# A change to a kernel

A Trainium2 kernel in raw Bass. Each change is traced through the code before it is run; then its result is given, and at the end why.

## The inputs

From the reference program:

~~~python
D_MODEL = 1024
BATCH = 1
SEQ = 1024
DEPTH = 1
DEC_BATCH = 8
DEC_SEQ = 8
PAST_LEN = 1024
PAGE_SIZE = 128
SB_HEADS = 8
SB_HEAD_DIM = 64
SB_WIDTH = SB_HEADS * SB_HEAD_DIM
SB_BLOCK = 128
SB_BIAS_INIT = -6.0
GLA_HEADS = 4
GLA_KEY_DIM = 64
GLA_VAL_DIM = 128
GLA_QK_WIDTH = GLA_HEADS * GLA_KEY_DIM
GLA_V_WIDTH = GLA_HEADS * GLA_VAL_DIM
GLA_GATE_RANK = 16
GLA_GATE_TEMP = 16.0
GLA_CHUNK = 16
MIX_WIDTH = SB_WIDTH + GLA_V_WIDTH
D_FF = 4 * D_MODEL
NORM_EPS = 1e-6
IN_SPLITS = (SB_WIDTH, SB_WIDTH, SB_WIDTH, GLA_QK_WIDTH, GLA_QK_WIDTH, GLA_V_WIDTH, GLA_V_WIDTH, GLA_GATE_RANK)
IN_WIDTH = 3 * SB_WIDTH + 2 * GLA_QK_WIDTH + 2 * GLA_V_WIDTH + GLA_GATE_RANK
kernel_name = "stickbreak_gla_hybrid_step"
_drawn_inputs = setup_inputs
def setup_inputs(seed: int = 0) -> dict:
    key = jax.random.key(seed)
    ks = jax.random.split(key, 24)
    n_pages = PAST_LEN // PAGE_SIZE
    n_used = DEC_BATCH * n_pages
    n_phys = n_used + max(1, n_used // 4)
    f32 = jnp.float32
    nrm = lambda k, s, sc: jax.random.normal(k, s, f32) * sc
    perm = jax.random.permutation(ks[7], n_phys)[:n_used].astype(jnp.int32)
    return {
        "x_prompt": nrm(ks[0], (BATCH, SEQ, D_MODEL), 1.0),
        "x_sample": nrm(ks[1], (DEC_BATCH, DEC_SEQ, D_MODEL), 1.0),
        "c_prompt": nrm(ks[2], (BATCH, D_MODEL), 1.0),
        "c_sample": nrm(ks[3], (DEC_BATCH, D_MODEL), 1.0),
        "cache_k": nrm(ks[4], (DEPTH, n_phys, PAGE_SIZE, SB_HEADS, SB_HEAD_DIM), 1.0),
        "cache_v": nrm(ks[5], (DEPTH, n_phys, PAGE_SIZE, SB_HEADS, SB_HEAD_DIM), 1.0),
        "state_gla": nrm(ks[6], (DEPTH, DEC_BATCH, GLA_HEADS, GLA_KEY_DIM, GLA_VAL_DIM), 0.3),
        "page_table": perm.reshape(DEC_BATCH, n_pages),
        "w_ada": nrm(ks[8], (DEPTH, D_MODEL, 6 * D_MODEL), 0.5 * D_MODEL ** -0.5),
        "b_ada": nrm(ks[9], (DEPTH, 6 * D_MODEL), 0.01),
        "g_mix": 1.0 + nrm(ks[10], (DEPTH, D_MODEL), 0.02),
        "w_in": nrm(ks[11], (DEPTH, D_MODEL, IN_WIDTH), D_MODEL ** -0.5),
        "b_sb": SB_BIAS_INIT + nrm(ks[20], (DEPTH, SB_HEADS), 0.5),
        "w_gla_gate": nrm(ks[12], (DEPTH, GLA_GATE_RANK, GLA_QK_WIDTH), GLA_GATE_RANK ** -0.5),
        "b_gla_gate": nrm(ks[13], (DEPTH, GLA_QK_WIDTH), 0.01),
        "g_gla_out": 1.0 + nrm(ks[14], (DEPTH, GLA_VAL_DIM), 0.02),
        "w_out": nrm(ks[15], (DEPTH, MIX_WIDTH, D_MODEL), MIX_WIDTH ** -0.5),
        "g_ffn": 1.0 + nrm(ks[16], (DEPTH, D_MODEL), 0.02),
        "w_up": nrm(ks[17], (DEPTH, D_MODEL, D_FF), D_MODEL ** -0.5),
        "w_down": nrm(ks[18], (DEPTH, D_FF, D_MODEL), D_FF ** -0.5),
        "g_final": 1.0 + nrm(ks[19], (D_MODEL,), 0.02),
    }
def setup_inputs(seed=0):
    import zlib
    import numpy as np
    out = dict(_drawn_inputs(seed))
    spreads = {}
    factors = {'cache_k': 3.261,
     'b_sb': 7.384,
     'b_gla_gate': 8.0,
     'g_gla_out': 26.539,
     'g_ffn': 6.151,
     'g_final': 7.956}
    for name, (base, spread) in spreads.items():
        noise = np.random.default_rng([zlib.crc32(name.encode()), seed]).standard_normal(out[name].shape)
        drawn = base * np.exp(spread * noise) if base else spread * noise
        out[name] = __import__('jax').numpy.asarray(drawn.astype(out[name].dtype))
    for name, factor in factors.items():
        out[name] = (out[name] * factor).astype(out[name].dtype)
    return out
~~~

## The kernel

This version passes the check below. Parts that the changes do not touch are left out, as marked.

~~~python
from contextlib import ExitStack, contextmanager
import concourse.bass as bass
from concourse import mybir
F32 = mybir.dt.float32
F32R = mybir.dt.float32r
BF16 = mybir.dt.bfloat16
ALU = mybir.AluOpType
ACT = mybir.ActivationFunctionType
P = 128
D = 1024
KD = D // P
TP = 1024
NSEQ, NEW = 8, 8
TS = NSEQ * NEW
T = TP + TS
NT = TP // P
# ... lines 17 to 20 left out
GH, GK, GV = 4, 64, 128
# ... lines 22 to 31 left out
SUB = 32
# ... lines 33 to 42 left out
class Program:
# ... lines 44 to 62 left out
    def sb(self, name, shape, dt=F32, ctx=None):
        made = (ctx or self.ctx).enter_context(self.nc.sbuf_tensor(name, shape, dt))
        size = 1
        for n in shape[1:]:
            size *= n
        self.offsets[name] = self.nc.sbuf_base - 4 * size
# ... lines 69 to 71 left out
    def over(self, name, size, dt, tensor, at=0):
        offset = self.offsets[self.names[id(tensor)]] + 4 * at
        return self.nc.alloc_sbuf_tensor_at(name, [P, size], dt, offset=offset)[:]
    def sem(self, name):
        return self.nc.alloc_semaphore(name=name)
    @contextmanager
    def part(self):
        before = self.nc.snapshot_sems()
# ... lines 80 to 84 left out
def seq_row(a, n=NSEQ, w=NEW):
    return a.rearrange("p (s o) -> p s o", o=1).to_broadcast([P, n, w])
# ... lines 87 to 91 left out
class Panels:
# ... lines 93 to 104 left out
    def first_lo(self, pool):
        pool.wait_ge(self.hi_done, 1)
        pool.tensor_tensor(self.lo[0][:], self.raw[0][:], self.hi[0][:], ALU.subtract).then_inc(self.lo_done, 1)
# ... lines 108 to 118 left out
def add_bias(dve, g, bank, c0, tile, n):
    bias = g.vecT[:, VEC_B + tile:VEC_B + tile + n].rearrange("p (m o) -> p m o", o=1).to_broadcast([P, n, NMOD])
    src = bank[:, c0:c0 + n * NMOD].rearrange("p (m r) -> p m r", m=n)
    return dve.tensor_tensor(g.modT[:, tile:tile + n, :], src, bias, ALU.add)
def scale_gain(dve, g, mul, part, at):
    gain = g.vecT[:, at:at + KD].rearrange("p (k o) -> p k o", o=1).to_broadcast([P, KD, NMOD])
    return dve.scalar_tensor_tensor(out=mul[:], in0=g.modT[:, part * KD:(part + 1) * KD, :], scalar=1.0, in1=gain,
                                    op0=ALU.add, op1=ALU.mult)
class FirstNorm:
# ... lines 128 to 179 left out
    def normed(self, dve, i):
        n = P if i < 8 else TS
        dve.wait_ge(self.s_rstd, self.at(i))
        dve.tensor_scalar(self.x[i][0:n], self.x[i][0:n], self.ss[0:n, i:i + 1], None, ALU.mult).then_inc(self.s_xn, 1)
# ... lines 184 to 211 left out
    def low(self, dve, u):
# ... lines 213 to 220 left out
        if self.on_dve(u):
            at_least(dve, self.s_lo, u - 2)
            dve.tensor_scalar(t, self.bank(u)[:, 0:w], g.mul1[:, k, 0:1], g.mod(SH1, k), ALU.mult, ALU.add).then_inc(self.s_td, 1)
# ... lines 224 to 226 left out
        dve.tensor_tensor(g.op_lo[:, k, cols], t, g.op_hi[:, k, cols], ALU.subtract).then_inc(self.s_lo, 1)
    def samples(self, dve, u):
        g = self.g
        rows = lambda a: a.rearrange("p k (s o) -> p k s o", o=1).to_broadcast([P, KD, NSEQ, NEW])
# ... lines 231 to 234 left out
        dve.tensor_tensor(seqs, self.bank(u).rearrange("p (k s t) -> p k s t", k=KD, s=NSEQ), rows(g.mul1[:, :, 1:NMOD]),
                          ALU.mult).then_inc(self.s_dt, 1)
# ... lines 237 to 241 left out
        dve.tensor_tensor(lo, xsn, hi, ALU.subtract).then_inc(self.s_lo, 1)
def stage_start(g, w_in, n1):
    nc, io = g.nc, g.io
    NCH = 2 * D // 512
    with ExitStack() as ctx:
# ... lines 247 to 270 left out
        with nc.Block() as block:
# ... lines 272 to 326 left out
            def _(dve):
# ... lines 328 to 336 left out
                dve.tensor_tensor(g.cT[:, :, 0:NMOD], cx[:], spare[:], ALU.mult).then_inc(s_silu, 1)
# ... lines 338 to 389 left out
def stage_project_in(g, w, hT_hi, hT_lo, n1, vst):
# ... lines 391 to 395 left out
    N9 = NT + 1
# ... lines 397 to 400 left out
    groups += [(p, tt, 0) for p in range(V0, NP) for tt in range(N9)]
# ... lines 402 to 406 left out
    GATE_AT = NF + N9
# ... lines 408 to 411 left out
    with ExitStack() as ctx:
        stg = [g.sb(f"in_stage{i}", [P, T], ctx=ctx) for i in range(4)]
        knat = g.sb("in_k", [P, N9, SB], ctx=ctx)
# ... lines 415 to 417 left out
        nx, bc = (free[:, i * 2 * T:(i + 1) * 2 * T].rearrange("p (m t) -> p m t", m=2) for i in range(2))
# ... lines 419 to 438 left out
        with nc.Block() as block:
            @block.sync
            def _(sp):
# ... lines 442 to 444 left out
                def store_tokens(dst_p, dst_s, src, stored=s_vo):
                    sp.dma_start(dst_p.rearrange("(n p) c -> p n c", p=P), src[:, 0:NT, :]).then_inc(stored, 16)
                    sp.dma_start(dst_s, src[0:TS, NT, :]).then_inc(stored, 16)
                sp.dma_start(wg[:], io["w_gla_gate"][0]).then_inc(s_wg, 16)
                for p in range(NP):
# ... lines 450 to 456 left out
                    if p == V0:
                        sp.wait_ge(s_kc[0], NU // 2)
                        sp.wait_ge(s_kc[1], NU // 2)
                        sp.dma_start(io["k_prompt"].rearrange("l b (n p) h d -> p (l b n) (h d)", p=P), knat[:, 0:NT, :]).then_inc(s_ko, 16)
                        sp.dma_start(io["k_sample"].rearrange("l s t h d -> (l s t) (h d)"), knat[0:TS, NT, :]).then_inc(s_ko, 16)
# ... lines 462 to 469 left out
                sp.dma_start(g.logdecay, bc).then_inc(s_go, 16)
# ... lines 471 to 478 left out
            def _(pool):
                for p in range(1, NP):
# ... lines 481 to 489 left out
                    pool.tensor_tensor(w.lo[p % 2][:, :, 0:n], w.raw[p % 2][:, :, 0:n], w.hi[p % 2][:, :, 0:n],
                                       ALU.subtract).then_inc(w.lo_done, 1)
            @block.tensor
            def _(pe):
# ... lines 494 to 496 left out
                def turn(u):
# ... lines 498 to 502 left out
                    for i in range(4 * b, min(4 * b + 4, N9)):
                        m = P if i < NT else TS
                        last = pe.transpose(g.bank[NB + u % 2][0:m, (i - 4 * b) * P:(i - 4 * b + 1) * P], stg[f % 4][:, i * P:i * P + m], g.ident[:])
                    last.then_inc(s_kt, 1)
                for j, (p, m, c) in enumerate(groups):
# ... lines 508 to 513 left out
                    for k in range(KD):
# ... lines 515 to 523 left out
                        else:
                            n = P if m < NT else TS
# ... lines 526 to 545 left out
            def evacuate(eng, copy, mine):
                def k_turn(u):
# ... lines 548 to 553 left out
                    else:
                        copy(knat[0:TS, NT, c0:c0 + P], src[0:TS, 0:P]).then_inc(s_kc[mine], 1)
                def group(j):
# ... lines 557 to 567 left out
                    else:
                        n = P if m < NT else TS
# ... lines 570 to 572 left out
            def in_order(mine, group, k_turn, extra, unit, stats, gate):
                for j in range(len(groups)):
                    extra(j)
                    gate(j - GATE_AT)
# ... lines 577 to 586 left out
            def _(dve):
# ... lines 588 to 591 left out
                def gate(u):
                    if u == -1:
                        dve.tensor_scalar(negb[:], g.vecT[:, 16:18], -1.0, None, ALU.mult).then_inc(s_gd, 1)
                    if u == 10:
                        dve.wait_ge(s_ga, 9)
                        dve.scalar_tensor_tensor(out=flat(nx), in0=flat(nx), scalar=0.0, in1=flat(bc), op0=ALU.max,
                                                 op1=ALU.add).then_inc(s_gd, 1)
                    if u in (12, 14):
                        m = (u - 12) // 2
                        dve.wait_ge(s_rs, 3)
                        dve.wait_ge(s_gd, 2)
                        dve.tensor_tensor_scan(bc[:, m, :], reset[:], nx[:, m, :], 0.0, ALU.mult, ALU.add).then_inc(s_gd, 1)
                in_order(1, group, k_turn, lambda j: None, lambda u: n1.low(dve, u), lambda i: n1.normed(dve, i), gate)
            @block.scalar
            def _(act):
# ... lines 607 to 620 left out
                def gate(u):
                    if 0 <= u - 1 < len(GATES):
                        m, c = GATES[u - 1]
                        t0, tw = CHUNKS[c]
                        if u == 1:
                            act.wait_ge(s_ko, 32)
                            act.wait_ge(s_gd, 1)
                        act.wait_ge(s_gp, u)
                        act.activation(nx[:, m, t0:t0 + tw], g.bank[NB + (u - 1) % 2][:, 0:tw], ACT.Identity, scale=-1.0,
                                       bias=negb[:, m:m + 1]).then_inc(s_ga, 1)
                    if u == 7:
                        act.wait_ge(s_ga, 6)
                        act.activation(bc, nx, ACT.Abs).then_inc(s_ga, 1)
                    if u == 8:
                        act.wait_ge(s_ga, 7)
                        act.activation(bc, bc, ACT.Exp, scale=-1.0).then_inc(s_ga, 1)
                    if u == 9:
                        act.wait_ge(s_ga, 8)
                        act.activation(bc, bc, ACT.Ln, bias=1.0).then_inc(s_ga, 1)
                in_order(0, group, k_turn, split, lambda u: n1.high(act, u), lambda i: n1.stats(act, i), gate)
    return s_vl
class PairOperands:
# ... lines 643 to 660 left out
    def streamed(self, ctx):
# ... lines 662 to 666 left out
        self.v = sb("pa_v", [P, NT, SB])
        self.bias = sb("pa_bias_rows", [P, HEADS, P], F32R)
    def load_bias(self, sp):
        sp.dma_start(self.b[:], self.g.io["b_sb"].to_broadcast([P, HEADS])).then_inc(self.s_b, 16)
# ... lines 671 to 673 left out
    def load_values(self, sp):
        v = self.g.io["v_prompt"].rearrange("l b (n p) h d -> p (l b n) (h d)", p=P)
        for half in (slice(4, NT), slice(0, 4)):
            sp.dma_start(self.v[:, half, :], v[:, half, :]).then_inc(self.s_v, 16)
    def scale(self, pool, p, slot):
        pool.wait_ge(self.loaded[slot], 32 * (p // 2 + 1))
        pool.tensor_scalar(self.q[slot][:], self.q[slot][:], HD ** -0.5, 0.0, ALU.mult, ALU.add).then_inc(self.scaled, 1)
# ... lines 681 to 696 left out
    def bias_rows(self, dve):
# ... lines 698 to 700 left out
        dve.tensor_tensor(self.b[:], self.b[:], self.b_hi[:].bitcast(F32), ALU.subtract).then_inc(self.s_bd, 1)
        dve.wait_ge(self.s_bd, 2)
        dve.wait_ge(self.s_bz, 1)
        for r, src in ((0, self.b_hi[:].bitcast(F32)), (32, self.b[:]), (64, self.b_hi[:].bitcast(F32)), (96, self.b[:])):
            row = src[r:r + 1].rearrange("p (h o) -> p h o", o=1).to_broadcast([1, HEADS, P])
            dve.tensor_copy(self.bias[r:r + 1], row).then_inc(self.s_bd, 1)
def stage_project_gla_and_sample_attention(g, prompt, s_vl):
# ... lines 708 to 712 left out
    with ExitStack() as ctx:
# ... lines 714 to 785 left out
        with nc.Block() as block:
            @block.sync
            def _(sp):
                sp.dma_start(table[:], io["page_table"].rearrange("s (o n) -> o (s n)", o=1)).then_inc(s_tab, 16)
                sp.dma_start(raw[0][:], w_in[:, TILES[0]:TILES[0] + P].rearrange("(k p) c -> p k c", p=P)).then_inc(s_raw[0], 16)
                sp.dma_start(bsb[:], io["b_sb"].to_broadcast([33, HEADS])).then_inc(s_bsb, 16)
# ... lines 792 to 819 left out
            def _(pool):
# ... lines 821 to 841 left out
                def low(i):
                    pool.wait_ge(s_hi, i + 1)
                    pool.tensor_tensor(wlo[i % 2][:], raw[i % 2][:], whi[i % 2][:], ALU.subtract).then_inc(s_lo, 1)
# ... lines 845 to 1022 left out
            def _(dve):
                dve.wait_ge(s_hi, 1)
                dve.tensor_tensor(wlo[0][:], raw[0][:], whi[0][:], ALU.subtract).then_inc(s_lo, 1)
                dve.wait_ge(s_bsb, 16)
                dve.wait_ge(s_c, 7)
                b = bsb[:].rearrange("o (j h q) -> o j h q", j=1, q=1).to_broadcast([33, NPAGE, HEADS, NEW])
# ... lines 1029 to 1031 left out
                dve.tensor_tensor(brow[32:33], b[32:33], brow[32:33], ALU.subtract).then_inc(s_cd, 1)
# ... lines 1033 to 1037 left out
                for h in range(2):
                    rows = slice(h * HD, (h + 1) * HD)
                    src = qnew[rows].rearrange("k p (s q) -> k p s q", s=NSEQ)
                    dve.tensor_scalar(qbd[rows, :, :, h * NEW:(h + 1) * NEW].rearrange("k s p q -> k p s q"), src, HD ** -0.5, None,
                                      ALU.mult).then_inc(s_cd, 1)
# ... lines 1043 to 1058 left out
                def sums(s):
# ... lines 1060 to 1068 left out
                    dve.tensor_tensor(a[:], Z, later[:], ALU.subtract).then_inc(s_x, 1)
# ... lines 1070 to 1102 left out
def stage_prompt_attention(g, ops):
# ... lines 1104 to 1130 left out
    with ExitStack() as ctx:
# ... lines 1132 to 1160 left out
        with g.nc.Block() as block:
# ... lines 1162 to 1281 left out
            def _(dve):
                def softplus(u, h):
# ... lines 1284 to 1294 left out
                    dve.tensor_tensor(ring(sl, NS, u, h), a, ring(sh, NS, u, h), ALU.subtract).then_inc(s_sl, inc)
                def carry_lo(u):
# ... lines 1297 to 1301 left out
                    dve.tensor_tensor(later[m % 2][rows, x:512], C[rows, x:512], later[m % 2][rows, x:512],
                                      ALU.subtract).then_inc(s_e, 1)
                def output(u):
# ... lines 1305 to 1309 left out
                    dve.tensor_tensor(g.op_lo[:, p, cols], O, g.op_hi[:, p, cols], ALU.subtract).then_inc(s_ol, 1)
# ... lines 1311 to 1314 left out
                dve.tensor_tensor(g.op_lo[:, 0:4, TP:T], samples, g.op_hi[:, 0:4, TP:T], ALU.subtract).then_inc(s_so, 1)
# ... lines 1316 to 1326 left out
def stage_gla(g, first, s_first):
    nc, io = g.nc, g.io
    NSUB = P // SUB
    MID = SUB // 2 - 1
    QS = GK ** -0.5
    HALF = slice(0, GK), slice(GK, P)
    with ExitStack() as ctx:
# ... lines 1334 to 1336 left out
        rg = [sb(f"gl_r{i}", [P, GH, P]) for i in range(3)]
        sr2 = sb("gl_silu", [P, 2, GH, P])
        sr = [sr2[:, i] for i in range(2)]
# ... lines 1340 to 1342 left out
        bc = sb("gl_bc", [P, 2, T])
# ... lines 1344 to 1348 left out
        dec = sb("gl_dec", [P, 2, NT + NSEQ])
        ki = [sb(f"gl_ki{i}", [P, 2, NSUB, P]) for i in range(2)]
# ... lines 1351 to 1354 left out
        on = [on2[:, i] for i in range(2)]
        fin2 = sb("gl_fin", [P, 2, GH, P])
        fin = [fin2[:, i] for i in range(2)]
        sq = sb("gl_sq", [P, GH, GV])
        rs = sb("gl_rstd", [P, NT + 1, GH])
        tri = sb("gl_tri", [P, P])
        rowm = sb("gl_rowmask", [TS, NSEQ])
        spare = sb("gl_sample_operands", [P, 2, 1024])
        qm = spare[:, 0].rearrange("k (m s t) -> k m s t", m=2, s=NSEQ)
        colm = spare[:, 1, 0:512].rearrange("k (s t) -> k s t", s=NSEQ)
        kinv = spare[:, 1, 512:640].rearrange("k (m t) -> k m t", m=2)
        qs = spare[:, 1, 640:896].rearrange("k (m h t) -> k m h t", m=2, h=2)
        tri8 = spare[0:TS, 1, 896:960]
        kem = [sb("gl_kem0", [TS, 2 * P]), g.sample_o[0:TS].rearrange("k p s q -> k (p s q)")]
        own = [first[:, 4 * i:4 * i + 4, :] for i in range(2)]
        wa = own + [t[:].rearrange("p a h t -> p (a h t)").rearrange("p (k c) -> p k c", k=4) for t in (pt2, on2, fin2, sr2)]
        wa += [spare[:, i].rearrange("p (k c) -> p k c", k=4) for i in range(2)]
        arow = [sb(f"ada2_rows{i}", [P, 512]) for i in range(2)]
        st = sb("gl_state", [P, GH, GV])
        s0 = sb("gl_s0", [P, NSEQ, GH, GV])
        NADA = 4 * D // 512
        SLOT = [2, 3, 4, 5, 0, 1, 3, 4] + [t % 2 + 3 * (t & 2) for t in range(8, 4 * NADA)]
        BEFORE = [max([u for u in range(t) if SLOT[u] == SLOT[t]], default=-1) for t in range(4 * NADA)]
        s_wa = [g.sem(f"ada2_w{i}_loaded") for i in range(len(wa))]
        s_am = g.sem("ada2_quarter_summed")
        s_ar = g.sem("ada2_rows_copied")
        s_at = g.sem("ada2_rows_transposed")
        s_ae = g.sem("ada2_mod_done")
        s_gin = g.sem("gl_gate_inputs_loaded")
        s_k = g.sem("gl_k_loaded")
        s_q = g.sem("gl_q_loaded")
        s_r = [g.sem(f"gl_r{i}_loaded") for i in range(3)]
        s_s0 = g.sem("gl_s0_loaded")
        s_c = g.sem("gl_constants")
        s_z = g.sem("gl_zeroed")
# ... lines 1390 to 1396 stand in the diff
        s_sc = g.sem("gl_scored")
        s_cl = g.sem("gl_clamped")
        s_pt = g.sem("gl_masked")
        s_oo = g.sem("gl_o")
        s_ds = g.sem("gl_ds")
        s_st = g.sem("gl_state_updated")
        s_sq = g.sem("gl_squares")
        s_rl = g.sem("gl_rstd_ln")
        s_rs = g.sem("gl_rstd_done")
        s_on = g.sem("gl_on_done")
        s_ot = g.sem("gl_on_transposed")
        s_fin = g.sem("gl_fin_done")
        s_fh = g.sem("gl_fin_hi")
        s_fl = g.sem("gl_fin_lo")
        s_out = g.sem("gl_stored")
        s_v = [g.sem(f"gl_v{i}_loaded") for i in range(3)]
        s_vs = g.sem("gl_v_sample_loaded")
        s_eb = g.sem("gl_exp_bc")
        s_qd = g.sem("gl_qdec_done")
        s_se = g.sem("gl_silu_act")
        s_sd = g.sem("gl_silu_exponent")
        s_sm = g.sem("gl_silu_done")
        s_km = g.sem("gl_kem_done")
        s_x = g.sem("gl_sample_dve")
        s_xp = g.sem("gl_sample_pe")
        KT, SC, OB, DS, OT, XP = g.bank[0], g.bank[1:3], g.bank[3:5], g.bank[5], g.bank[6], g.bank[0][:, 2 * P:4 * P]
        ADA = [g.bank[b] for b in (7, 6, 7, 7, 7, 7, 7, 7)]
        N9 = NT + 1
        def tile(i):
            return slice(i * P, i * P + (P if i < NT else TS))
        def nth(n):
            return NT if n == 0 else n - 1
        def size(n):
            return TS if n == 0 else P
        with nc.Block() as block:
            @block.sync
            def _(sp):
                sp.dma_start(bc[:], g.logdecay).then_inc(s_gin, 16)
# ... lines 1435 to 1441 left out
                def load_r(n):
                    if n >= 3:
                        sp.wait_ge(s_fin, n - 2)
                    sp.dma_start(rg[n % 3][:, :, 0:size(n)],
# ... lines 1446 to 1457 left out
                sp.dma_start(vs[:], g.vgnat[tile(NT)]).then_inc(s_vs, 16)
# ... lines 1459 to 1472 left out
                for n in range(N9):
# ... lines 1474 to 1476 left out
                    if n + 2 < NT:
# ... lines 1478 to 1481 left out
                    if 3 <= n + 2 < N9:
                        load_r(n + 2)
                sp.wait_ge(s_am, 4 * NADA)
                sp.dma_start(first[:], io["w_out"][0][:, 0:PANEL].rearrange("(k p) c -> p k c", p=P)).then_inc(s_first, 16)
                sp.wait_ge(s_st, 4 * NT)
                outp = io["state_prompt"][0, 0].rearrange("(m h) k v -> h m k v", h=2)
                for h in range(2):
                    for m in range(2):
                        sp.dma_start(outp[h, m], st[HALF[h], 2 * m + h, :]).then_inc(s_out, 16)
                sp.wait_ge(s_x, 1 + 4 * NSEQ)
                outs = io["state_sample"][0].rearrange("s (m h) k v -> h m k s v", h=2)
                for h in range(2):
                    for m in range(2):
                        sp.dma_start(outs[h, m], s0[HALF[h], :, 2 * m + h, :]).then_inc(s_out, 16)
            @block.gpsimd
            def _(pool):
                pool.memset(s0[:], 0.0).then_inc(s_z, 1)
                pool.memset(st[:], 0.0).then_inc(s_z, 1)
                pool.memset(qi[0][:], 0.0).then_inc(s_z, 1)
                pool.memset(qi[1][:], 0.0).then_inc(s_z, 1)
                pool.memset(qs[:], 0.0).then_inc(s_z, 1)
                pool.memset(tri[:], 1.0).then_inc(s_c, 1)
                pool.memset(tri8[:], 1.0).then_inc(s_c, 1)
                pool.memset(rowm[:], 1.0).then_inc(s_c, 1)
                pool.memset(colm[:], 1.0).then_inc(s_c, 1)
                pool.wait_ge(s_c, 4)
                def keep(out, pattern, base, mult):
                    pool.affine_select(out=out, in_=out, compare_op=ALU.is_ge, fill=0.0, base=base,
                                       pattern=pattern, channel_multiplier=mult).then_inc(s_c, 1)
                keep(tri[:], [[1, P]], 0, -1)
                t8 = tri8.rearrange("k (s q) -> k s q", s=NSEQ)
                keep(t8, [[NEW, NSEQ], [1, NEW]], 0, -1)
                keep(rowm[:], [[-NEW, NSEQ]], 0, 1)
                keep(colm[:], [[-NEW, NSEQ], [1, TS]], 0, 0)
                pool.wait_ge(s_c, 8)
# ... lines 1517 to 1527 stand in the diff
                    act.wait_ge(s_am, 4 * i + 4)
                    at_least(act, s_at, i - 1)
                    act.copy(arow[i % 2][:], ADA[i]).then_inc(s_ar, 1)
                act.wait_ge(s_gin, 16)
                act.activation(dec[:, :, 0:NT], bc[:, :, P - 1:TP:P], ACT.Exp, scale=-GATE)
                act.activation(dec[:, :, NT:], bc[:, :, TP + NEW - 1:T:NEW], ACT.Exp, scale=-GATE).then_inc(s_a, 1)
                act.wait_ge(s_d, 2)
                act.activation(kend[:], kend[:], ACT.Exp, scale=GATE).then_inc(s_a, 1)
                act.wait_ge(s_d, 4)
                act.activation(nx[:, :, 0:TP], nx[:, :, 0:TP], ACT.Exp, scale=-GATE).then_inc(s_a, 1)
                act.activation(kinv[:], bc[:, :, TP:T], ACT.Exp, scale=GATE).then_inc(s_a, 1)
                act.activation(nx[:, :, TP:T], bc[:, :, TP:T], ACT.Exp, scale=-GATE).then_inc(s_a, 1)
                def key_exps(i):
                    if i >= 2:
# ... lines 1542 to 1548 stand in the diff
                    at_least(act, s_ds, n - 2)
                    to = kn[nth(n) % 2] if n else kns
                    act.copy(to[:], KT[0:size(n), 0:2 * P]).then_inc(s_kn, 1)
                def norms(i):
                    rows = size(i)
                    act.wait_ge(s_oo, i + 1)
                    for h in range(GH):
                        act.activation(sq[0:rows, h], OB[i % 2][0:rows, h * GV:(h + 1) * GV], ACT.Square,
                                       accum_out=rs[0:rows, i, h:h + 1]).then_inc(s_sq, 1)
                    act.wait_ge(s_sq, GH * (i + 1))
                    act.activation(rs[0:rows, i], rs[0:rows, i], ACT.Ln, scale=1.0 / GV, bias=g.eps[0:rows, :]).then_inc(s_rl, 1)
                    act.wait_ge(s_rl, i + 1)
                    act.activation(rs[0:rows, i], rs[0:rows, i], ACT.Exp, scale=-0.5).then_inc(s_rs, 1)
                def gate_ln(i):
                    x = sr[i % 2][:, :, 0:size(i)]
                    act.wait_ge(s_r[i % 3], 16 * (i // 3 + 1))
                    if i >= 2:
                        act.wait_ge(s_fin, i - 1)
                    act.activation(x, rg[i % 3][:, :, 0:x.shape[2]], ACT.Abs).then_inc(s_se, 1)
                    act.wait_ge(s_se, 4 * i + 1)
                    act.activation(x, x, ACT.Exp, scale=-1.0).then_inc(s_se, 1)
                    act.wait_ge(s_se, 4 * i + 2)
                    act.activation(x, x, ACT.Ln, bias=1.0).then_inc(s_se, 1)
                def gate_exp(i):
                    x = sr[i % 2][:, :, 0:size(i)]
                    act.wait_ge(s_sd, i + 1)
                    act.activation(x, x, ACT.Exp).then_inc(s_se, 1)
                def fin_hi(n):
                    act.wait_ge(s_fin, n + 1)
                    act.copy(g.op_hi[:, GH:2 * GH, tile(nth(n))], fin[n % 2][:, :, 0:size(n)]).then_inc(s_fh, 1)
                key_exps(0)
                ada_rows(0)
                copy_kn(0)
                for n in range(N9):
                    gate_ln(n)
                    norms(n)
                    if n + 1 < NT:
                        key_exps(n + 1)
                    if n + 1 < N9:
# ... lines 1588 to 1593 left out
                fin_hi(N9 - 1)
            @block.vector
            def _(dve):
                nd = [0]
                def pre(ins):
                    nd[0] += 1
                    ins.then_inc(s_d, 1)
                dve.wait_ge(s_gin, 16)
                for n, w, t0 in ((NT, P, 0), (NSEQ, NEW, TP)):
                    b = bc[:, :, t0:t0 + n * w].rearrange("k m (n w) -> k m n w", w=w)
                    pre(dve.tensor_tensor(kend[:, :, t0:t0 + n * w].rearrange("k m (n w) -> k m n w", w=w), b,
                                          b[:, :, :, w - 1:w].to_broadcast([P, 2, n, w]), ALU.subtract))
                dve.wait_ge(s_q, 16)
                dve.wait_ge(s_k, 16)
                for m in range(2):
                    b = bc[:, m, 0:TP].rearrange("k (n w) -> k n w", w=SUB)
                    pre(dve.tensor_tensor(nx[:, m, 0:TP].rearrange("k (n w) -> k n w", w=SUB), b,
                                          b[:, :, MID:MID + 1].to_broadcast([P, TP // SUB, SUB]), ALU.subtract))
                def ada_mod(i):
                    dve.wait_ge(s_at, i + 1)
                    add_bias(dve, g, ADA[i], 0, 2 * KD + 4 * i, 4).then_inc(s_ae, 1)
                dve.wait_ge(s_a, 2)
                pre(dve.tensor_tensor(kend[:], kend[:], k[:], ALU.mult))
                dve.wait_ge(s_a, 5)
                dve.wait_ge(s_z, 5)
                pre(dve.scalar_tensor_tensor(out=kinv[:], in0=kinv[:], scalar=BIG, in1=k[:, :, TP:T], op0=ALU.min, op1=ALU.mult))
                for h in range(2):
                    pre(dve.scalar_tensor_tensor(out=qs[HALF[h], :, h, :], in0=nx[HALF[h], :, TP:T], scalar=QS,
                                                 in1=q[HALF[h], :, TP:T], op0=ALU.mult, op1=ALU.mult))
                dve.wait_ge(s_d, 8)
                dve.scalar_tensor_tensor(out=nx[:, :, TP:T], in0=nx[:, :, TP:T], scalar=QS, in1=q[:, :, TP:T],
                                         op0=ALU.mult, op1=ALU.mult).then_inc(s_x, 1)
                dve.wait_ge(s_x, 1)
                dve.wait_ge(s_c, 11)
                for m in range(2):
                    pre(dve.tensor_tensor(qm[:, m], nx[:, m, TP:T].rearrange("k (o t) -> k o t", o=1).to_broadcast([P, NSEQ, TS]),
                                          colm[:], ALU.mult))
# ... lines 1631 to 1638 stand in the diff
                def keys(i):
                    for m in range(2):
                        dve.wait_ge(s_E, 2 * i + m + 1)
                        dve.scalar_tensor_tensor(out=ki[i % 2][:, m], in0=ki[i % 2][:, m], scalar=BIG,
                                                 in1=k[:, m:m + 1, tile(i)].to_broadcast([P, NSUB, P]),
                                                 op0=ALU.min, op1=ALU.mult).then_inc(s_ki, 1)
                    if i >= 2:
                        dve.wait_ge(s_oo, i)
                    dve.wait_ge(s_eb, i + 1)
                    dve.scalar_tensor_tensor(out=qdec[i % 2][:], in0=eb[i % 2][:], scalar=QS, in1=q[:, :, tile(i)],
                                             op0=ALU.mult, op1=ALU.mult).then_inc(s_qd, 1)
                    for h in range(2):
                        dve.scalar_tensor_tensor(out=qi[i % 2][HALF[h], :, h, :], in0=nx[HALF[h], :, tile(i)], scalar=QS,
                                                 in1=q[HALF[h], :, tile(i)], op0=ALU.mult, op1=ALU.mult).then_inc(s_qd, 1)
                def scores(i):
                    rows = size(i)
                    s = SC[i % 2][0:rows].rearrange("k (h t) -> k h t", h=GH)[:, :, 0:rows]
                    p = pt[i % 2][0:rows, :, 0:rows]
                    dve.wait_ge(s_sc, i + 1)
                    if i >= 2:
                        dve.wait_ge(s_oo, i - 1)
                    dve.tensor_scalar(p, s, BIG, -BIG, ALU.min, ALU.max).then_inc(s_cl, 1)
                    dve.wait_ge(s_cl, i + 1)
                    mask = (tri[:] if i else tri8).rearrange("k (o t) -> k o t", o=1).to_broadcast([rows, GH, rows])
                    dve.tensor_tensor(p, p, mask, ALU.mult).then_inc(s_pt, 1)
                def normed(i):
                    rows = size(i)
                    dve.wait_ge(s_rs, i + 1)
                    if i == 0:
                        dve.wait_ge(s_am, 8)
                    if i >= 2:
                        dve.wait_ge(s_ot, i - 1)
                    dve.tensor_tensor(on[i % 2][0:rows], OB[i % 2][0:rows].rearrange("t (h v) -> t h v", h=GH),
                                      rs[0:rows, i].rearrange("t (h o) -> t h o", o=1).to_broadcast([rows, GH, GV]),
                                      ALU.mult).then_inc(s_on, 1)
                def gate_exponent(i):
                    w = size(i)
                    x = sr[i % 2][:, :, 0:w]
                    dve.wait_ge(s_se, 4 * i + 3)
                    dve.scalar_tensor_tensor(out=x, in0=rg[i % 3][:, :, 0:w], scalar=0.0, in1=x, op0=ALU.min,
                                             op1=ALU.subtract).then_inc(s_sd, 1)
                def gated(i):
                    w = size(i)
                    dve.wait_ge(s_ot, i + 1)
# ... lines 1683 to 1690 stand in the diff
                                             op1=ALU.mult).then_inc(s_fin, 1)
                def state(i):
                    dve.wait_ge(s_ds, i + 1)
                    at_least(dve, s_st, 4 * i)
                    for h in range(GH):
                        r = HALF[h % 2]
                        dve.scalar_tensor_tensor(out=st[r, h, :], in0=st[r, h, :], scalar=dec[r, h // 2, i:i + 1],
                                                 in1=DS[r, h * GV:(h + 1) * GV], op0=ALU.mult, op1=ALU.add).then_inc(s_st, 1)
                def mask_keys(q_):
                    at_least(dve, s_xp, q_ - 1)
                    dve.wait_ge(s_kn, 1)
                    dve.tensor_scalar(kem[q_ % 2][:, :], kns[:], rowm[:, q_:q_ + 1], None, ALU.mult).then_inc(s_km, 1)
                def sample_state(q_):
                    dve.wait_ge(s_xp, q_ + 1)
                    for h in range(GH):
                        r = HALF[h % 2]
                        c0 = h // 2 * GV
                        dve.scalar_tensor_tensor(out=s0[r, q_, h, :], in0=s0[r, q_, h, :], scalar=dec[r, h // 2, NT + q_:NT + q_ + 1],
                                                 in1=XP[r, c0:c0 + GV], op0=ALU.mult, op1=ALU.add).then_inc(s_x, 1)
                key_distances(0)
                for n in range(N9 + 1):
                    if n > 1:
                        state(n - 2)
                    if n < N9:
                        scores(n)
                    if n > 1:
                        sample_state(n - 2)
                    if n > 0:
                        normed(n - 1)
                    if n == 1:
# ... lines 1721 to 1728 stand in the diff
                        ada_mod(0)
                    elif n + 1 < NADA:
                        ada_mod(n + 1)
                    if n == NADA - 2:
                        scale_gain(dve, g, g.mul2, SC2, KD)
                    if 1 <= n <= NSEQ:
                        mask_keys(n - 1)
                    if n > 0:
                        gated(n - 1)
            @block.tensor
            def _(pe):
                def turn_keys(n):
                    rows = size(n)
                    if n > 0:
                        pe.wait_ge(s_kn, n)
                    for m in range(2):
                        last = pe.transpose(KT[0:rows, m * P:(m + 1) * P], kend[:, m, tile(nth(n))], g.ident[:])
                    last.then_inc(s_kt, 1)
                def score(n):
                    at_least(pe, s_pt, n - 1)
                    if n > 0:
                        i = nth(n)
                        pe.wait_ge(s_qd, 3 * i + 3)
                        out = SC[n % 2][:].rearrange("k (m h t) -> k m h t", m=2, h=2)
                        for m in range(2):
                            for b in range(NSUB):
                                c = slice(b * SUB, (b + 1) * SUB)
                                last = pe.matmul(out[:, m, :, c], ki[i % 2][:, m, b, :], qi[i % 2][:, m, :, c],
                                                 start=True, stop=True)
                    else:
                        out = SC[0][0:TS].rearrange("k (m h t) -> k m h t", m=2, h=2)
                        for m in range(2):
                            last = pe.matmul(out[:, m, :, 0:TS], kinv[:, m, :], qs[:, m], start=True, stop=True)
                    last.then_inc(s_sc, 1)
                def output(n):
                    rows, i = size(n), nth(n)
# ... lines 1765 to 1799 left out
                def turn_out(n):
                    rows = size(n)
# ... lines 1802 to 1816 left out
                def sample_outer(q_):
                    pe.wait_ge(s_km, q_ + 1)
                    pe.wait_ge(s_x, 1 + 4 * q_)
                    pe.wait_ge(s_kn, min(q_ + 3, N9))
# ... lines 1821 to 1834 left out
                for n in range(N9):
# ... lines 1836 to 1842 left out
                    if 0 < n < NT:
# ... lines 1844 to 1855 left out
                turn_out(NT)
    return s_out
class SecondNorm:
# ... lines 1859 to 1880 left out
    def normed(self, dve, j):
# ... lines 1882 to 1889 left out
        if j % 2:
            dve.scalar_tensor_tensor(out=self.xn[j % 4][:, 0:w], in0=g.x1T[:, k, cols], scalar=g.mul2[:, k, 0:1],
                                     in1=self.rb[:, cols], op0=ALU.mult, op1=ALU.mult).then_inc(self.s_xn, 1)
        else:
            dve.tensor_tensor(self.xn[j % 4][:, 0:w], g.x1T[:, k, cols], self.rb[:, cols], ALU.mult).then_inc(self.s_xn, 1)
# ... lines 1895 to 1905 left out
    def low_dve(self, dve, j):
# ... lines 1907 to 1909 left out
        dve.scalar_tensor_tensor(out=g.op_lo[:, k, cols], in0=self.xn[j % 4][:, 0:w], scalar=g.mod(SH2, k),
                                 in1=g.op_hi[:, k, cols], op0=ALU.add, op1=ALU.subtract).then_inc(self.s_lod, 1)
    def low_pool(self, pool, j):
# ... lines 1913 to 1915 left out
        pool.tensor_tensor(g.op_lo[:, k, cols], self.mod[j // 2 % 2][:, 0:w], g.op_hi[:, k, cols], ALU.subtract).then_inc(self.s_lop, 1)
    def samples(self, dve, xsn):
        g = self.g
        rows = lambda a: a.rearrange("p k (s o) -> p k s o", o=1).to_broadcast([P, KD, NSEQ, NEW])
        seqs = xsn.rearrange("p k (s t) -> p k s t", s=NSEQ)
        hi, lo = g.op_hi[:, :, TP:T], g.op_lo[:, :, TP:T]
        rstd = self.rb[:, TP:T].rearrange("p (o t) -> p o t", o=1).to_broadcast([P, KD, TS])
        dve.wait_ge(self.s_rb, 3)
        dve.tensor_tensor(xsn, g.x1T[:, :, TP:T], rstd, ALU.mult).then_inc(self.s_sn, 1)
        dve.wait_ge(self.s_sn, 1)
        dve.tensor_tensor(seqs, seqs, rows(g.mul2[:, :, 1:NMOD]), ALU.mult).then_inc(self.s_sn, 1)
# ... lines 1927 to 1931 left out
        dve.tensor_tensor(lo, xsn, hi, ALU.subtract).then_inc(self.s_sn, 1)
# ... lines 1933 to 1937 left out
def stage_project_out_and_norm(g, w, w_mlp, n2, s_states):
# ... lines 1939 to 1945 left out
    with ExitStack() as ctx:
# ... lines 1947 to 1965 left out
        with nc.Block() as block:
# ... lines 1967 to 1984 left out
            def _(pool):
                def lo(l):
                    pool.wait_ge(w.hi_done, l + 1)
                    pool.tensor_tensor(w.lo[l % 2][:], w.raw[l % 2][:], w.hi[l % 2][:], ALU.subtract).then_inc(w.lo_done, 1)
# ... lines 1989 to 2037 left out
            def _(dve):
                w.first_lo(dve)
                for j, (c, kc) in enumerate(groups):
# ... lines 2041 to 2045 left out
                    if c == 2:
                        t = tmp[kc % 2]
                        dve.tensor_tensor(by_seq(t[:]), by_seq(b[:, pw:tw]), seq_row(g.modT[:, GA1 * KD + kc, 1:NMOD]), ALU.mult).then_inc(s_tm, 1)
# ... lines 2049 to 2051 left out
                    dve.scalar_tensor_tensor(out=out, in0=b[:, 0:pw], scalar=g.mod(GA1, kc), in1=out, op0=ALU.mult,
# ... lines 2053 to 2059 left out
            def _(pe):
                def turn(j):
# ... lines 2062 to 2065 left out
                    for i in range(3):
                        m = P if 3 * c + i < NT else TS
# ... lines 2068 to 2111 left out
def stage_mlp_and_final(g, w, h_hi, h_lo, n2):
# ... lines 2113 to 2126 left out
    with ExitStack() as ctx:
# ... lines 2128 to 2178 left out
        N9 = NT + 1
# ... lines 2180 to 2182 left out
        ss = g.sb("fin_ss", [P, N9, 2], ctx=ctx)
        rs = g.sb("fin_rstd", [P, N9], ctx=ctx)
# ... lines 2185 to 2195 left out
        def fin_bank(t, half):
            return g.bank[half if t == NT else 4 + 2 * (t % 2) + half]
        def fin_rows(t):
            return P if t < NT else TS
# ... lines 2200 to 2239 left out
        def split_lo(eng, i, done):
# ... lines 2241 to 2244 left out
            eng.tensor_tensor(lo, src, hi.bitcast(F32), ALU.subtract).then_inc(done, 1)
        with nc.Block() as block:
            @block.sync
            def _(sp):
# ... lines 2249 to 2294 left out
                for i in range(3, NI + 1):
# ... lines 2296 to 2306 left out
                    if i == NI - 2:
# ... lines 2308 to 2311 left out
                        sp.dma_start(gain, io["g_final"].rearrange("(o d) -> o d", o=1).to_broadcast([P, D])).then_inc(s_g, 16)
                for t in range(N9):
                    n = fin_rows(t)
                    sp.wait_ge(s_y, 2 * t + 2)
                    sp.dma_start(yp[t * P:(t + 1) * P] if t < NT else ys, y[t % 3][0:n]).then_inc(s_out[t % 3], 16)
# ... lines 2317 to 2319 left out
            def _(pool):
                def quadrant(a, k, t):
                    return a[:, k, t * NH:(t + 1) * NH]
                def token_sums(p):
# ... lines 2324 to 2327 left out
                    for x, q in enumerate(SUMMED):
# ... lines 2329 to 2332 left out
                        pool.tensor_tensor(ts[:, nth % NTS], quadrant(aq[p % 2], k0, t0), quadrant(aq[p % 2], k1, t1),
                                           ALU.add if sign > 0 else ALU.subtract).then_inc(s_tm, 1)
# ... lines 2335 to 2337 left out
                def t_lo(i):
                    pool.wait_ge(s_thi, i + 1)
                    pool.tensor_tensor(T_LO[i % 3][:, 0:rows_of(i)], four(T_RAW[i % 3])[:, 0:rows_of(i)], T_HI[i % 3].bitcast(F32)[:, 0:rows_of(i)],
                                       ALU.subtract).then_inc(s_tlo, 1)
# ... lines 2342 to 2344 left out
                for p in range(NPAIR - 1):
                    pool.wait_ge(w.hi_done, p + 2)
                    pool.tensor_tensor(w.lo[(p + 1) % 2][:], w.raw[(p + 1) % 2][:], w.hi[(p + 1) % 2][:], ALU.subtract).then_inc(w.lo_done, 1)
# ... lines 2348 to 2429 left out
            def _(dve):
# ... lines 2431 to 2437 left out
                dve.tensor_scalar(nga[:], g.modT[:, GA2 * KD:(GA2 + 1) * KD, 0:1].rearrange("p k o -> p (k o)"), -1.0, None,
                                  ALU.mult).then_inc(s_cz, 1)
                def weight_sum(i):
# ... lines 2441 to 2447 left out
                    dve.tensor_tensor(s_view(S_RAW[i % 2], i), q[h0, k0][:, 0:pairs(i)], q[h1, k1][:, 0:pairs(i)],
                                      ALU.add if sign > 0 else ALU.subtract).then_inc(s_sum, 1)
# ... lines 2450 to 2452 left out
                def evacuate(i, k):
# ... lines 2454 to 2457 left out
                    for half, t, sign in product(i)[4]:
# ... lines 2459 to 2463 left out
                        gate = g.mod(GA2, kc) if sign > 0 else nga[:, kc:kc + 1]
                        dve.scalar_tensor_tensor(out=out, in0=bank[:, 0:pw], scalar=gate, in1=out, op0=ALU.mult,
                                                 op1=ALU.add).then_inc(s_ad, 1)
                        done += 1
                        if pw < NQ:
                            at_least(dve, s_ad, done - 2)
                            c = csamp[:, kc, :]
                            dve.tensor_tensor(c, c, bank[:, pw:NQ], ALU.add if sign > 0 else ALU.subtract).then_inc(s_ad, 1)
                            done += 1
                def add(n, kc, c, b):
# ... lines 2474 to 2479 left out
                    dve.scalar_tensor_tensor(out=out, in0=b[:, 0:pw], scalar=g.mod(GA2, kc), in1=out, op0=ALU.mult,
                                             op1=ALU.add).then_inc(s_dn, 1)
                def add_samples():
                    rows = g.modT[:, GA2 * KD:(GA2 + 1) * KD, 1:NMOD].rearrange("p k (s o) -> p k s o", o=1).to_broadcast([P, KD, NSEQ, NEW])
                    by_rows = csamp[:].rearrange("p k (s t) -> p k s t", s=NSEQ)
                    dve.wait_ge(s_sa, KD)
                    dve.tensor_tensor(by_rows, by_rows, rows, ALU.mult).then_inc(s_sa, 1)
# ... lines 2487 to 2492 left out
                def scaled(t):
# ... lines 2494 to 2497 left out
                    for half in range(2):
                        cols = slice(half * 512, half * 512 + 512)
                        dve.scalar_tensor_tensor(out=y[t % 3][0:n, cols], in0=fin_bank(t, half)[0:n], scalar=rs[0:n, t:t + 1],
                                                 in1=gain[0:n, cols], op0=ALU.mult, op1=ALU.mult).then_inc(s_y, 1)
                for p in range(NPAIR):
# ... lines 2503 to 2507 left out
                    for i, m, c in up_groups(p):
                        t0, tw = CHUNKS[c]
                        dve.wait_ge(s_re, i + 1)
                        dve.tensor_tensor(aq[p % 2][:, m, t0:t0 + tw], r[i % 3][:, 0:tw], r[i % 3][:, 0:tw], ALU.mult).then_inc(s_sq, 1)
# ... lines 2512 to 2602 left out
def build(nc, io):
    with ExitStack() as ctx:
# ... lines 2605 to 2607 left out
        with ExitStack() as c:
            ops = PairOperands(g, c)
            with g.part():
                with ExitStack() as early:
                    w_in = Panels(g, early, "in")
                    v = [g.sb(f"in_v{i}", [P, NT + 1, SB], ctx=early) for i in range(2)]
# ... lines 2614 to 2653 left out
~~~

## The check

Each version is built for the chip and then run in the instruction-level simulator with its race detector on. The run must end, and the outputs must be finite and agree with the reference within bounds. A version can fail by a data race, a semaphore race, a deadlock, NaN or inf, wrong values, a read of memory that it has not written, or a refusal by the build. The simulator fills memory that was never written with NaN and refuses most reads of bytes that still belong to an earlier tile. The race detector takes semaphore waits and drains, with what follows from them, as order. Queue order serves between TensorE's matmuls and transposes, except in the row-tile case below; on another engine it does not order a compute instruction's write after an earlier compute instruction's read, whatever the distance. It also counts as data races, when nothing orders them, two engines on one PSUM bank and 32-partition quadrant, reads included; two matmuls from different row tiles of one tiling mode into one bank and quadrant; and two Pool instructions in which different Q7 cores both read or both write the same 16 partitions, the cores being counted from each operand's start partition. A wait on an engine's compute instruction covers its earlier compute instructions. Most reads of SBUF or PSUM bytes last written under another tensor's name are refused, padding included.

## Change 1, to the kernel above

~~~diff
--- before.py
+++ after.py
@@ -1390,7 +1390,8 @@
         s_a = g.sem("gl_act_pre")
         s_d = g.sem("gl_dve_pre")
         s_E = g.sem("gl_ki_exp")
-        s_D = g.sem("gl_ki_diff")
+        s_D = g.sem("gl_ki_diff_by_vector")
+        s_DP = g.sem("gl_ki_diff_by_gpsimd")
         s_ki = g.sem("gl_ki_done")
         s_kt = g.sem("gl_kend_transposed")
         s_kn = g.sem("gl_kn_copied")
@@ -1517,11 +1518,30 @@
                 keep(t8, [[-NEW, NSEQ], [0, NEW]], 0, 1)
                 keep(rowm[:], [[NEW, NSEQ]], NEW - 1, -1)
                 keep(colm[:], [[NEW, NSEQ], [-1, TS]], NEW - 1, 0)
-                for n in range(N9):
+                def fin_lo(n):
                     cols = tile(nth(n))
                     pool.wait_ge(s_fh, n + 1)
                     pool.tensor_tensor(g.op_lo[:, GH:2 * GH, cols], fin[n % 2][:, :, 0:size(n)],
                                        g.op_hi[:, GH:2 * GH, cols], ALU.subtract).then_inc(s_fl, 1)
+                def key_distances(i):
+                    b = bc[:, :, tile(i)]
+                    mid = b.rearrange("k m (n w) -> k m n w", w=SUB)[:, :, :, MID:MID + 1]
+                    pool.wait_ge(s_sc, i)
+                    for m in range(2):
+                        pool.tensor_tensor(ki[i % 2][:, m], b[:, m:m + 1, :].to_broadcast([P, NSUB, P]),
+                                           mid[:, m].to_broadcast([P, NSUB, P]), ALU.subtract).then_inc(s_DP, 1)
+                def gate(i):
+                    x = sr[i % 2][:, :, 0:size(i)]
+                    pool.wait_ge(s_se, 4 * i + 4)
+                    pool.tensor_tensor(x, x, rg[i % 3][:, :, 0:size(i)], ALU.mult).then_inc(s_sm, 1)
+                for n in range(N9 + 1):
+                    if 1 <= n < NT - 1:
+                        key_distances(n + 1)
+                    if n > 1:
+                        fin_lo(n - 2)
+                    if n > 0:
+                        gate(n - 1)
+                fin_lo(N9 - 1)
             @block.scalar
             def _(act):
                 def ada_rows(i):
@@ -1542,7 +1562,10 @@
                         act.wait_ge(s_qd, 3 * (i - 1))
                     act.activation(eb[i % 2][:], bc[:, :, tile(i)], ACT.Exp, scale=-GATE).then_inc(s_eb, 1)
                     for m in range(2):
-                        act.wait_ge(s_D, 2 * i + m + 1)
+                        if i < 2:
+                            act.wait_ge(s_D, 2 * i + m + 1)
+                        else:
+                            act.wait_ge(s_DP, 2 * (i - 2) + m + 1)
                         act.activation(ki[i % 2][:, m], ki[i % 2][:, m], ACT.Exp, scale=GATE).then_inc(s_E, 1)
                 def copy_kn(n):
                     act.wait_ge(s_kt, n + 1)
@@ -1631,8 +1654,6 @@
                 def key_distances(i):
                     b = bc[:, :, tile(i)]
                     mid = b.rearrange("k m (n w) -> k m n w", w=SUB)[:, :, :, MID:MID + 1]
-                    if i >= 2:
-                        dve.wait_ge(s_sc, i)
                     for m in range(2):
                         dve.tensor_tensor(ki[i % 2][:, m], b[:, m:m + 1, :].to_broadcast([P, NSUB, P]),
                                           mid[:, m].to_broadcast([P, NSUB, P]), ALU.subtract).then_inc(s_D, 1)
@@ -1683,8 +1704,6 @@
                     if i >= 2:
                         dve.wait_ge(s_fl, i - 1)
                     x = sr[i % 2][:, :, 0:w]
-                    dve.wait_ge(s_se, 4 * i + 4)
-                    dve.tensor_tensor(x, x, rg[i % 3][:, :, 0:w], ALU.mult).then_inc(s_sm, 1)
                     dve.wait_ge(s_sm, i + 1)
                     dve.scalar_tensor_tensor(out=fin[i % 2][:, :, 0:w], in0=OT[:].rearrange("v (h t) -> v h t", h=GH)[:, :, 0:w],
                                              scalar=g.vecT[:, 18:19], in1=x, op0=ALU.mult,
@@ -1721,8 +1740,8 @@
                         ada_mod(1)
                     if n < NT:
                         keys(n)
-                    if n + 1 < NT:
-                        key_distances(n + 1)
+                    if n == 0:
+                        key_distances(1)
                     if n < N9:
                         gate_exponent(n)
                     if n == 0:
~~~

### Trace

1. The diff, hunk by hunk.
- Semaphores: `s_D` gets a new name string, and `s_DP` is added.
- Pool: the plain `for n in range(N9)` low-part loop becomes `fin_lo`. `key_distances(i)` (reads `bc`, writes `ki[i % 2]`, waits `s_sc`, increments `s_DP`) and `gate(i)` (writes `sr[i % 2]`, reads `rg[i % 3]`, waits `s_se`, increments `s_sm`) are new. A loop of `N9 + 1` trips and a closing `fin_lo(N9 - 1)` follow.
- ACT `key_exps`: waits `s_D` for i < 2, otherwise `s_DP`.
- DVE `key_distances`: loses its `s_sc` wait.
- DVE `gated`: loses the `s_se` wait and the multiply.
- DVE loop: `key_distances(1)` at n == 0 only.

2. Counts of the distance semaphores. DVE calls `key_distances(0)` before its loop and `key_distances(1)` at n = 0, giving `s_D` = 4. ACT waits for 1, 2 (i = 0) and 3, 4 (i = 1). Pool calls `key_distances(n + 1)` under `1 <= n < NT - 1`, so n = 1..6 and i = 2..7, two increments each, giving `s_DP` = 12. ACT waits `2 * (i - 2) + m + 1`: i = 2 waits 1, 2; i = 4 waits 5, 6; i = 7 waits 11, 12. `key_exps(n + 1)` runs only for `n + 1 < NT`, so i = 7 is the last. Every tile has one producer and the counts agree. Each semaphore has one incrementing engine in the printed lines, so no wait can be met by mixed increments.

3. Does Pool overwrite `ki[i % 2]` while it is still in use? For i = 2 the previous tenant is tile 0. It was written by DVE `key_distances(0)`, by ACT Exp and by DVE `keys(0)`, and read by PE `score(1)`, since `nth(1)` = 0. Pool waits `pool.wait_ge(s_sc, i)`, i.e. 2, which is score(0) and score(1). Score(1) waited `s_qd` >= 3, which covers DVE's earlier `s_ki` instructions, and those waited on `s_E`. For i = 5 the tenant is tile 3, read by score(4), and `s_sc` >= 5 covers it. For i = 7 the tenant is tile 5, read by score(6), and `s_sc` >= 7 covers it. Ordered.

4. Is `bc` loaded for Pool, which has no wait on `s_gin`? DVE waits `s_gin` 16 before anything feeding `s_qd`. PE waits `s_qd` before score(1), and Pool waits `s_sc` >= 2. The DMA is therefore ordered before the read through that chain. No printed line overwrites `bc` afterwards.

5. Are the Pool operands legal? `ki`, `bc`, `sr` and `rg` are all `sb(...)` tensors, thus SBUF; none is in PSUM, which the Trainium skill forbids to this engine. The output is `[P, NSUB, P]` = [128, 4, 128]. `b[:, m:m + 1, :]` is [128, 1, 128] broadcast to that shape, and `mid[:, m]` is [128, 4, 1] broadcast to that shape. In the gate all three patterns are [128, 4, w]. The dtype is F32 as before.

6. Do Pool's neighbours conflict between Q7 cores? The Trainium skill warns that consecutive Pool instructions are no barrier between cores when one reads partitions that another core wrote. Every new operand starts at partition 0 and spans 128, so core k keeps its own 16 partitions. The earlier memsets and `affine_select`s printed also start at partition 0. No new Pool instruction reads what an earlier Pool instruction wrote. Does one write what an earlier Pool instruction read, with only queue order between? `ki` is not read by Pool at all. `sr[i % 2]` is next written by Pool in `gate(i + 2)`, but `s_se` 4(i + 2) + 4 comes after ACT `gate_ln(i + 2)`, which waited `s_fin` >= i + 1, which followed `s_sm` >= i + 1. Closed.

7. The gate's data. `gate(i)` waits `s_se` >= 4i + 4. The printed ACT increments are three from `gate_ln` and one from `gate_exp`, and `gate_ln`'s own waits, 4i + 1 and 4i + 2, fit that order. At i = 0 the wait is 4, at i = 4 it is 20, at i = 8 it is 36. `gate_exp` waited on `s_sd`, so DVE's write of x is finished. `gate_ln` waited on `s_r[i % 3]`, so the `rg` load is ordered too. At i = 0 the width is 64, `size(0)`.

8. Reuse after the gate. DVE `gated(i)` keeps `dve.wait_ge(s_sm, i + 1)` before reading x, and that wait now also implies the removed `s_se` wait. `rg[n % 3]` is reloaded after `s_fin` >= n - 2, thus after `gated(n - 3)` and through `s_sm` after Pool's read. `sr` is rewritten by ACT only after `s_fin` >= i - 1. Both close on `s_fin`.

9. The removed `dve.wait_ge(s_sc, i)`: for i = 0 and 1 it never applied. Later DVE writes to `ki` are `keys(i)`, which wait `s_E`, which follows `s_DP` and hence `s_sc` >= i. DVE's `scores(n)` has its own `s_sc` wait of n + 1. Nothing leaned on the removed wait alone.

10. Can the Pool order deadlock? Pool trip n is kd(n + 1), fin_lo(n - 2), gate(n - 1). At trip 1, kd(2) needs score(1). That needs `keys(0)`, in DVE trip 0, which needs no Pool gate. gate(0) then needs `gate_exponent(0)`, in DVE trip 0, and ACT `gate_exp(0)`. DVE trip 1 meets scores(1) on `s_sc` 2 before it reaches gated(0), so Pool's kd wait asks for nothing that DVE has not already passed when it needs the gate.

11. Middle trip n = 4: kd(5) needs `s_sc` 5, the same count that DVE scores(4) waits for before gated(3). fin_lo(2) needs fin_hi(2), hence gated(2) in DVE trip 3, which needs gate(2) from Pool trip 3, already issued. gate(3) needs gate_exponent(3), DVE trip 3. In turn, DVE keys(4) needs key_exps(4) in ACT trip 3, which needs kd(4), first in Pool trip 3, behind gate(1) only. `gated(3)` needs `s_fl` >= 2, fin_lo(1), from Pool trip 3. No cycle appears.

12. The ACT placement of `fin_hi` and `gate_exp` lies in the omitted lines 1588 to 1593. `fin_hi(N9 - 1)` after the loop points to `fin_hi(n - 1)` within it. With `gate_exp(n)` before or after it: `fin_hi(n - 1)` needs gated(n - 1), which needs gate(n - 1) from `gate_exp(n - 1)`, an earlier trip. Either order progresses.

13. Last trips. Pool n = 7 and 8 have no kd. n = 9 does fin_lo(7), then gate(8), and after the loop fin_lo(8). DVE trip 9 runs gated(8), needing `s_sm` 9 and `s_fl` >= 7; fin_lo(6) ran in Pool trip 8. fin_lo(7) needs ACT fin_hi(7), from gated(7), DVE trip 8, whose gate(7) is in Pool trip 8. Totals are `s_fl` = 9 and `s_sm` = 9, as before.

14. The `fin` buffers: `gated(i)` still waits `s_fl` >= i - 1, so Pool's read of tile i - 2 is done. `sr2` serves as weight slot 5, used by quarter t = 3 only. `ada_rows(0)`, with `s_am` 4, precedes `gate_ln(0)` on ACT and gate(0) follows by `s_se`, so the PE's read there is ordered.

15. Weighing. No fault was found. The riskiest new access is Pool's write of `ki[i % 2]`, closed by `pool.wait_ge(s_sc, i)`. Next is the in-place gate, closed by `pool.wait_ge(s_se, 4 * i + 4)` and DVE's `s_sm` wait. The arithmetic is unchanged fp32. What remains uncertain is the omitted ACT and PE orders. The forecast is a pass.

Verdict before the run: it passes the check (chance of passing: 90 in 100).

### Result

The version passed the check. It also gave the right result on a Trainium2 chip.

## Why change 1 passed

A near version failed with a semaphore race:

~~~text
SemaphoreRace: Activation (I-9243) waits for semaphore $133 gl_ki_diff >= 3, which can be met by DVE (I-9523) (incremented it to 3) and also by Pool (I-9153) (incremented it to 5), Pool (I-9154) (incremented it to 6): on hardware the wait may pass after either.
~~~

From that version to this one:

~~~diff
--- before.py
+++ after.py
@@ -1391,5 +1391,6 @@
         s_d = g.sem("gl_dve_pre")
         s_E = g.sem("gl_ki_exp")
-        s_D = g.sem("gl_ki_diff")
+        s_D = g.sem("gl_ki_diff_by_vector")
+        s_DP = g.sem("gl_ki_diff_by_gpsimd")
         s_ki = g.sem("gl_ki_done")
         s_kt = g.sem("gl_kend_transposed")
@@ -1526,9 +1527,8 @@
                     b = bc[:, :, tile(i)]
                     mid = b.rearrange("k m (n w) -> k m n w", w=SUB)[:, :, :, MID:MID + 1]
-                    if i >= 2:
-                        pool.wait_ge(s_sc, i)
+                    pool.wait_ge(s_sc, i)
                     for m in range(2):
                         pool.tensor_tensor(ki[i % 2][:, m], b[:, m:m + 1, :].to_broadcast([P, NSUB, P]),
-                                           mid[:, m].to_broadcast([P, NSUB, P]), ALU.subtract).then_inc(s_D, 1)
+                                           mid[:, m].to_broadcast([P, NSUB, P]), ALU.subtract).then_inc(s_DP, 1)
                 def gate(i):
                     x = sr[i % 2][:, :, 0:size(i)]
@@ -1563,5 +1563,8 @@
                     act.activation(eb[i % 2][:], bc[:, :, tile(i)], ACT.Exp, scale=-GATE).then_inc(s_eb, 1)
                     for m in range(2):
-                        act.wait_ge(s_D, 2 * i + m + 1)
+                        if i < 2:
+                            act.wait_ge(s_D, 2 * i + m + 1)
+                        else:
+                            act.wait_ge(s_DP, 2 * (i - 2) + m + 1)
                         act.activation(ki[i % 2][:, m], ki[i % 2][:, m], ACT.Exp, scale=GATE).then_inc(s_E, 1)
                 def copy_kn(n):
~~~

The change moves the distances of tiles 2 to 7 to Pool while tiles 0 and 1 stay on DVE. The place most likely to break is the semaphore ACT waits on before it exponentiates `ki[i % 2]`. The near version let both engines increment `gl_ki_diff`, and ACT waited `2 * i + m + 1` on it. Its wait for 3 (tile 1, m = 0) belongs to DVE's third increment, but the message says that Pool's increments to 5 and 6 could meet it too: nothing orders DVE's tile 1 subtraction before Pool's on that count. The rule, from the message, is that an increment which a wait did not count but which can meet it in place of one that it counted must be ordered after that wait or after the increments that it counted.

In this version DVE alone raises `s_D` to 4 and Pool alone raises `s_DP` to 12. ACT chooses by tile, `if i < 2:` for `s_D`, else `act.wait_ge(s_DP, 2 * (i - 2) + m + 1)`, so each wait names one producer's increment.

The buffer itself is kept by `pool.wait_ge(s_sc, i)`: for tile 2 the value 2 covers `score(1)`, the reader of tile 0. That wait applied for every Pool tile in the near version too, since Pool begins at tile 2; dropping its `if i >= 2:` alters nothing.

The trace in hindsight. The forecast was right. Step 2 decided it: `s_D` reaches 4, `s_DP` 12, one incrementing engine each. Step 3 closes the reuse of `ki`, step 7 the gate's `s_se` count.

Step 14 holds on recount: `sr2` is index 5 of `wa`, the first eight entries of `SLOT` give 5 at t = 3 only, and from t = 8 on `t % 2 + 3 * (t & 2)` gives only 0, 1, 6 and 7.

Step 12 rested on the omitted ACT lines. The pass settles for the simulator that their order makes no cycle; the chip run also gave the right result.

To carry over. When part of a loop's work moves to a second engine, check for each wait that every increment it does not count is ordered after the wait or after those it counts, and recount the waits from that engine's first trip.
